# Sliding-window attention in the second block: heads processed in pairs across ScalarE, VectorE and TensorE, with the probability-times-value outputs issued back to back

A Trainium2 kernel in raw Bass, reviewed for correctness before it was run.

## The reference

~~~python
import jax, jax.numpy as jnp
from jax import lax
import numpy as np
D_MODEL = 1024
BATCH = 1
SEQ = 256
DEPTH = 2
D_MIX = D_MODEL
CONV_CH = D_MIX // 2
SGU_CH = D_MIX - CONV_CH
CONV_GROUPS = 8
SGU_HEADS = 4
SGU_HEAD_DIM = SGU_CH // SGU_HEADS
CONV_WIDTH = 31
CHUNK = 128
D_IN = 2 * CONV_CH + 2 * SGU_CH
D_FF = 2816
N_EXPERTS = 8
TOP_K = 2
N_DENSE = (DEPTH + 1) // 2
N_MOE = DEPTH // 2
EPS = 1e-6
def rms_norm(x, g):
    xf = x.astype(jnp.float32)
    y = xf * lax.rsqrt(jnp.mean(xf * xf, axis=-1, keepdims=True) + EPS)
    return (y * g.astype(jnp.float32)).astype(x.dtype)
def group_layer_norm(x, n_groups, g, b):
    shp = x.shape
    xf = x.astype(jnp.float32).reshape(shp[:-1] + (n_groups, shp[-1] // n_groups))
    mu = jnp.mean(xf, axis=-1, keepdims=True)
    var = jnp.mean(jnp.square(xf - mu), axis=-1, keepdims=True)
    y = ((xf - mu) * lax.rsqrt(var + EPS)).reshape(shp)
    return (y * g.astype(jnp.float32) + b.astype(jnp.float32)).astype(x.dtype)
def causal_depthwise_conv(c, w, b):
    y = lax.conv_general_dilated(
        c, w, window_strides=(1,), padding=[(CONV_WIDTH - 1, 0)],
        dimension_numbers=('NWC', 'WIO', 'NWC'), feature_group_count=c.shape[-1])
    return y + b
def hybrid_mixer(h, w_in, conv_w, conv_b, conv_ng, conv_nb, sgu_ng, sgu_nb, sgu_w, sgu_b, w_out):
    B, S, _ = h.shape
    z = jnp.einsum('bsd,de->bse', h, w_in)
    a, gate, u, v = jnp.split(z, [CONV_CH, 2 * CONV_CH, 2 * CONV_CH + SGU_CH], axis=-1)
    c = a * jax.nn.sigmoid(gate)
    c = causal_depthwise_conv(c, conv_w, conv_b)
    c = jax.nn.silu(group_layer_norm(c, CONV_GROUPS, conv_ng, conv_nb))
    u = jax.nn.gelu(u, approximate=False)
    v = group_layer_norm(jax.nn.gelu(v, approximate=False), SGU_HEADS, sgu_ng, sgu_nb)
    n_chunks = S // CHUNK
    vc = v.reshape(B, n_chunks, CHUNK, SGU_HEADS, SGU_HEAD_DIM)
    mask = jnp.tril(jnp.ones((CHUNK, CHUNK), dtype=bool))
    ws = jnp.where(mask[None], sgu_w, jnp.zeros((), sgu_w.dtype))
    sp = jnp.einsum('hts,bnshd->bnthd', ws, vc) + jnp.transpose(sgu_b)[None, None, :, :, None]
    g_out = u * sp.reshape(B, S, SGU_CH)
    y = jnp.concatenate([c, g_out], axis=-1)
    return jnp.einsum('bse,ed->bsd', y, w_out)
def swiglu(h, wg, wu, wd):
    return jnp.einsum('...f,fd->...d', jax.nn.silu(h @ wg) * (h @ wu), wd)
def moe_swiglu(h, router, wg, wu, wd):
    B, S, D = h.shape
    ht = h.reshape(B * S, D)
    logits = jnp.einsum('td,de->te', ht, router).astype(jnp.float32)
    top_vals, top_idx = lax.top_k(logits, TOP_K)
    gates = jax.nn.softmax(top_vals, axis=-1)
    dense_gate = jnp.sum(jax.nn.one_hot(top_idx, N_EXPERTS, dtype=jnp.float32) * gates[..., None], axis=1)
    dense_gate = dense_gate.astype(h.dtype)
    out = jnp.zeros_like(ht)
    for e in range(N_EXPERTS):
        out = out + dense_gate[:, e:e + 1] * swiglu(ht, wg[e], wu[e], wd[e])
    return out.reshape(B, S, D)
def first_inputs(seed: int = 0) -> dict:
    key = jax.random.key(seed)
    ks = jax.random.split(key, 24)
    nrm = lambda k, shp, s: jax.random.normal(k, shp, jnp.float32) * s
    L = DEPTH
    return {
        "x": nrm(ks[0], (BATCH, SEQ, D_MODEL), 1.0),
        "norm_mix": 1.0 + nrm(ks[1], (L, D_MODEL), 0.05),
        "w_in": nrm(ks[2], (L, D_MODEL, D_IN), D_MODEL ** -0.5),
        "conv_w": nrm(ks[3], (L, CONV_WIDTH, 1, CONV_CH), CONV_WIDTH ** -0.5),
        "conv_b": nrm(ks[4], (L, CONV_CH), 0.02),
        "conv_ng": 1.0 + nrm(ks[5], (L, CONV_CH), 0.05),
        "conv_nb": nrm(ks[6], (L, CONV_CH), 0.02),
        "sgu_ng": 1.0 + nrm(ks[7], (L, SGU_CH), 0.05),
        "sgu_nb": nrm(ks[8], (L, SGU_CH), 0.02),
        "sgu_w": nrm(ks[9], (L, SGU_HEADS, CHUNK, CHUNK), CHUNK ** -0.5),
        "sgu_b": 1.0 + nrm(ks[10], (L, SGU_HEADS, CHUNK), 0.1),
        "w_out": nrm(ks[11], (L, D_MIX, D_MODEL), D_MIX ** -0.5),
        "norm_ffn": 1.0 + nrm(ks[12], (L, D_MODEL), 0.05),
        "ffn_wg": nrm(ks[13], (N_DENSE, D_MODEL, D_FF), D_MODEL ** -0.5),
        "ffn_wu": nrm(ks[14], (N_DENSE, D_MODEL, D_FF), D_MODEL ** -0.5),
        "ffn_wd": nrm(ks[15], (N_DENSE, D_FF, D_MODEL), D_FF ** -0.5),
        "moe_router": nrm(ks[16], (N_MOE, D_MODEL, N_EXPERTS), D_MODEL ** -0.5),
        "moe_wg": nrm(ks[17], (N_MOE, N_EXPERTS, D_MODEL, D_FF), D_MODEL ** -0.5),
        "moe_wu": nrm(ks[18], (N_MOE, N_EXPERTS, D_MODEL, D_FF), D_MODEL ** -0.5),
        "moe_wd": nrm(ks[19], (N_MOE, N_EXPERTS, D_FF, D_MODEL), D_FF ** -0.5),
        "norm_final": 1.0 + nrm(ks[20], (D_MODEL,), 0.05),
    }
def first_block(x, norm_mix, w_in, conv_w, conv_b, conv_ng, conv_nb, sgu_ng, sgu_nb, sgu_w, sgu_b,
              w_out, norm_ffn, ffn_wg, ffn_wu, ffn_wd, moe_router, moe_wg, moe_wu, moe_wd, norm_final):
    for l in range(DEPTH):
        h = rms_norm(x, norm_mix[l])
        x = x + hybrid_mixer(h, w_in[l], conv_w[l], conv_b[l], conv_ng[l], conv_nb[l],
                             sgu_ng[l], sgu_nb[l], sgu_w[l], sgu_b[l], w_out[l])
        h = rms_norm(x, norm_ffn[l])
        i = l // 2
        if l % 2 == 0:
            x = x + swiglu(h, ffn_wg[i], ffn_wu[i], ffn_wd[i])
        else:
            x = x + moe_swiglu(h, moe_router[i], moe_wg[i], moe_wu[i], moe_wd[i])
    return rms_norm(x, norm_final)
DEPTH_2 = 1
N_META = 16
BLOCK = 128
PAD = BLOCK - N_META
HEAD_DIM = 64
SB_HEADS = 8
SB_WIDTH = SB_HEADS * HEAD_DIM
SWA_Q_HEADS = 16
SWA_KV_HEADS = 2
SWA_GROUP = SWA_Q_HEADS // SWA_KV_HEADS
SWA_WIDTH = SWA_Q_HEADS * HEAD_DIM
SWA_KV_WIDTH = SWA_KV_HEADS * HEAD_DIM
WINDOW = 128
ROPE_THETA = 10000.0
RMS_EPS = 1e-6
SPLITS = (SB_WIDTH, SB_WIDTH, SB_WIDTH, SWA_WIDTH, SWA_KV_WIDTH, SWA_KV_WIDTH, SB_WIDTH, SWA_WIDTH, D_MODEL, D_MODEL)
IN_COLS = sum(SPLITS)
def rms_norm_2(x, g):
    xf = x.astype(jnp.float32)
    y = xf * lax.rsqrt(jnp.mean(xf * xf, axis=-1, keepdims=True) + RMS_EPS)
    return (y * g.astype(jnp.float32)).astype(x.dtype)
def rope(x, pos):
    half = HEAD_DIM // 2
    inv = ROPE_THETA ** (-jnp.arange(half, dtype=jnp.float32) / half)
    ang = pos.astype(jnp.float32)[:, None] * inv[None, :]
    cos = jnp.cos(ang)[None, :, None, :]
    sin = jnp.sin(ang)[None, :, None, :]
    x1 = x[..., :half].astype(jnp.float32)
    x2 = x[..., half:].astype(jnp.float32)
    out = jnp.concatenate([x1 * cos - x2 * sin, x2 * cos + x1 * sin], axis=-1)
    return out.astype(x.dtype)
def stick_breaking_attention(q, k, v, valid):
    B, L, H, d = q.shape
    scale = d ** -0.5
    outs = []
    for blk in range(L // BLOCK):
        q0 = blk * BLOCK
        end = q0 + BLOCK
        z = jnp.einsum('bqhd,bkhd->bhqk', q[:, q0:end], k[:, :end],
                       preferred_element_type=jnp.float32) * scale
        t = q0 + jnp.arange(BLOCK)
        s = jnp.arange(end)
        mask = (s[None, :] < t[:, None]) & valid[None, :end]
        log_beta = jax.nn.log_sigmoid(z)
        log_1m = jnp.where(mask, log_beta - z, 0.0)
        rev = lax.cumsum(log_1m, axis=3, reverse=True)
        suffix = jnp.concatenate([rev[..., 1:], jnp.zeros_like(rev[..., :1])], axis=-1)
        w = jnp.where(mask, jnp.exp(log_beta + suffix), 0.0)
        outs.append(jnp.einsum('bhqk,bkhd->bqhd', w.astype(v.dtype), v[:, :end]))
    return jnp.concatenate(outs, axis=1)
def sliding_window_sink_attention(q, k, v, sinks, valid):
    B, L, Hq, d = q.shape
    nb = L // BLOCK
    scale = d ** -0.5
    qb = q.reshape(B, nb, BLOCK, SWA_KV_HEADS, SWA_GROUP, d)
    def band(t):
        tb = t.reshape(B, nb, BLOCK, SWA_KV_HEADS, d)
        prev = jnp.pad(tb[:, :-1], ((0, 0), (1, 0), (0, 0), (0, 0), (0, 0)))
        return jnp.concatenate([prev, tb], axis=2)
    kb, vb = band(k), band(v)
    vblk = valid.reshape(nb, BLOCK)
    kvalid = jnp.concatenate([jnp.pad(vblk[:-1], ((1, 0), (0, 0)), constant_values=False), vblk], axis=1)
    scores = jnp.einsum('bnqhgd,bnkhd->bnhgqk', qb, kb,
                        preferred_element_type=jnp.float32) * scale
    diff = (BLOCK + jnp.arange(BLOCK))[:, None] - jnp.arange(2 * BLOCK)[None, :]
    mask = ((diff >= 0) & (diff < WINDOW))[None] & kvalid[:, None, :]
    scores = jnp.where(mask[None, :, None, None], scores, -jnp.inf)
    sink = sinks.astype(jnp.float32).reshape(SWA_KV_HEADS, SWA_GROUP)[None, None, :, :, None, None]
    sink = jnp.broadcast_to(sink, scores.shape[:-1] + (1,))
    probs = jax.nn.softmax(jnp.concatenate([scores, sink], axis=-1), axis=-1)[..., :-1]
    o = jnp.einsum('bnhgqk,bnkhd->bnqhgd', probs.astype(v.dtype), vb)
    return o.reshape(B, L, Hq * d)
def second_inputs(seed: int = 0) -> dict:
    key = jax.random.key(seed)
    ks = jax.random.split(key, 10)
    f32 = jnp.float32
    x = jax.random.normal(ks[0], (BATCH, SEQ, D_MODEL), f32)
    meta_tokens = jax.random.normal(ks[1], (N_META, D_MODEL), f32)
    norm_gain = 1.0 + 0.02 * jax.random.normal(ks[2], (DEPTH_2, D_MODEL), f32)
    w_in = jax.random.normal(ks[3], (DEPTH_2, D_MODEL, IN_COLS), f32) * D_MODEL ** -0.5
    w_branch_sb = jax.random.normal(ks[4], (DEPTH_2, SB_WIDTH, D_MODEL), f32) * SB_WIDTH ** -0.5
    w_branch_swa = jax.random.normal(ks[5], (DEPTH_2, SWA_WIDTH, D_MODEL), f32) * SWA_WIDTH ** -0.5
    w_out = jax.random.normal(ks[6], (DEPTH_2, D_MODEL, D_MODEL), f32) * D_MODEL ** -0.5
    attn_sinks = jax.random.normal(ks[7], (DEPTH_2, SWA_Q_HEADS), f32)
    final_norm_gain = 1.0 + 0.02 * jax.random.normal(ks[8], (D_MODEL,), f32)
    return {"x": x, "meta_tokens": meta_tokens, "norm_gain": norm_gain, "w_in": w_in,
            "w_branch_sb": w_branch_sb, "w_branch_swa": w_branch_swa, "w_out": w_out,
            "attn_sinks": attn_sinks, "final_norm_gain": final_norm_gain}
def second_block(x, meta_tokens, norm_gain, w_in, w_branch_sb, w_branch_swa, w_out, attn_sinks, final_norm_gain):
    B = x.shape[0]
    meta = jnp.broadcast_to(meta_tokens[None].astype(x.dtype), (B, N_META, D_MODEL))
    pad = jnp.zeros((B, PAD, D_MODEL), x.dtype)
    h = jnp.concatenate([pad, meta, x], axis=1)
    L = h.shape[1]
    idx = jnp.arange(L)
    valid = idx >= PAD
    pos = idx - PAD
    offsets = [int(o) for o in np.cumsum(SPLITS)[:-1]]
    for l in range(DEPTH_2):
        xn = rms_norm_2(h, norm_gain[l])
        proj = xn @ w_in[l]
        sb_q, sb_k, sb_v, sw_q, sw_k, sw_v, sb_z, sw_z, g_sb, g_sw = jnp.split(proj, offsets, axis=-1)
        o_sb = stick_breaking_attention(sb_q.reshape(B, L, SB_HEADS, HEAD_DIM),
                                        sb_k.reshape(B, L, SB_HEADS, HEAD_DIM),
                                        sb_v.reshape(B, L, SB_HEADS, HEAD_DIM), valid).reshape(B, L, SB_WIDTH)
        q = rope(sw_q.reshape(B, L, SWA_Q_HEADS, HEAD_DIM), pos)
        k = rope(sw_k.reshape(B, L, SWA_KV_HEADS, HEAD_DIM), pos)
        o_sw = sliding_window_sink_attention(q, k, sw_v.reshape(B, L, SWA_KV_HEADS, HEAD_DIM),
                                             attn_sinks[l], valid)
        y_sb = (o_sb * jax.nn.silu(sb_z)) @ w_branch_sb[l]
        y_sw = (o_sw * jax.nn.silu(sw_z)) @ w_branch_swa[l]
        merged = jax.nn.sigmoid(g_sb) * y_sb + jax.nn.sigmoid(g_sw) * y_sw
        h = h + merged @ w_out[l]
    return rms_norm_2(h, final_norm_gain)[:, BLOCK:]
def setup_inputs(seed=0):
    out = dict(first_inputs(seed))
    for name, value in second_inputs(seed + 1).items():
        if name != "x":
            out[name + "_2"] = value
    return out
def reference(
    x, norm_mix, w_in, conv_w, conv_b, conv_ng, conv_nb, sgu_ng, sgu_nb, sgu_w, sgu_b, w_out,
    norm_ffn, ffn_wg, ffn_wu, ffn_wd, moe_router, moe_wg, moe_wu, moe_wd, norm_final,
    meta_tokens_2, norm_gain_2, w_in_2, w_branch_sb_2, w_branch_swa_2, w_out_2, attn_sinks_2,
    final_norm_gain_2,
):
    x = first_block(
        x, norm_mix, w_in, conv_w, conv_b, conv_ng, conv_nb, sgu_ng, sgu_nb, sgu_w, sgu_b,
        w_out, norm_ffn, ffn_wg, ffn_wu, ffn_wd, moe_router, moe_wg, moe_wu, moe_wd, norm_final,
    )
    return second_block(
        x, meta_tokens_2, norm_gain_2, w_in_2, w_branch_sb_2, w_branch_swa_2, w_out_2,
        attn_sinks_2, final_norm_gain_2,
    )
_drawn_inputs = setup_inputs
def setup_inputs(seed=0):
    import zlib
    import numpy as np
    out = dict(_drawn_inputs(seed))
    spreads = {}
    factors = {'conv_nb': 3.478,
     'sgu_nb': 3.863,
     'norm_gain_2': 7.977,
     'attn_sinks_2': 8.0,
     'final_norm_gain_2': 2.707}
    for name, (base, spread) in spreads.items():
        noise = np.random.default_rng([zlib.crc32(name.encode()), seed]).standard_normal(out[name].shape)
        drawn = base * np.exp(spread * noise) if base else spread * noise
        out[name] = __import__('jax').numpy.asarray(drawn.astype(out[name].dtype))
    for name, factor in factors.items():
        out[name] = (out[name] * factor).astype(out[name].dtype)
    return out
~~~

## The kernel before

This version passed the check below.

Parts that the change does not touch are left out, as marked.

~~~python
import numpy as np
import concourse.bass as bass
from concourse import mybir
F32 = mybir.dt.float32
F32R = mybir.dt.float32r
BF16 = mybir.dt.bfloat16
I32 = mybir.dt.int32
ALU = mybir.AluOpType
ACT = mybir.ActivationFunctionType
AX = mybir.AxisListType
P = 128
T = 256
NB = T // P
D = 1024
KT = D // P
CC = 512
CT = CC // P
ZC = 4 * CC
TAPS = 31
SH = 4
FF = 2816
FT = FF // P
NE = 8
EPS = 1e-6
CAP = 96
STRIP = 32
STRIPS, TOKS = P // STRIP, CAP // STRIP
EXTRA = (2 * T) // (CAP + 1)
ITEMS = NE + EXTRA
NEG = -1e30
RAWS, SPLITS = 4, 3
RAWSB = 3
SLOT = 3072
MIX_CHUNKS = 12
FFN_CHUNKS = 24
TW = 352
QUADS, STEPS = 4, 8
STACK = T + 4 * (STEPS - 1)
STACK_COL = 16 + 2 * TAPS
WIDE = (384, 320)
PIECE0 = STRIPS * WIDE[0]
PIECE_TILES = tuple(w // STRIP for w in WIDE)
ESLOTS = 8
DOWN_N = D // STRIPS
LAST_COL = 7
LAYER_CHUNKS = MIX_CHUNKS + FFN_CHUNKS
MOE0 = LAYER_CHUNKS + MIX_CHUNKS
SLOTB = 2048
BCH_IN, BCH_SB, BCH_SW, BCH_OUT = 25, 2, 4, 4
META = 16
HD = 64
SBH, SWH, KVH = 8, 16, 2
SBW = SBH * HD
SWW = SWH * HD
KVW = KVH * HD
O_SBQ, O_SBK, O_SBV, O_SWQ = 0, 512, 1024, 1536
O_SWK, O_SWV, O_SBZ, O_SWZ = 2560, 2688, 2816, 3328
O_GSB, O_GSW = 4352, 5376
W2 = 512
TM = T + META
def constants():
    i = np.arange(P)
    ident = np.eye(P)
    iota = np.tile(i[None, :], (P, 1))
# ... lines 65 to 78 left out
    earlier = np.tile((e[None, :] < e[:, None]).astype(float).reshape(1, -1), (P, 1))
    masks_b = np.where(np.concatenate([before, np.ones((P, P))], 1) > 0, 0x3F80, 0).astype(np.uint16).view(np.float32)
    route = np.concatenate([masks_b, earlier.astype(np.float32), np.tile(e[None, :], (P, 1)).astype(np.float32)], 1)
# ... lines 82 to 101 left out
def model_program(nc, a, out):
# ... lines 103 to 106 left out
    def place(name, shape, dt, cursor=None):
        cur = at if cursor is None else cursor
        t = nc.alloc_sbuf_tensor_at(name, list(shape), dt, offset=cur[0])
        cur[0] += nbytes(shape, dt)
# ... lines 111 to 191 left out
    GAIN_BANKS = (2, 3)
# ... lines 193 to 214 left out
    xs, ys = (nc.dram_tensor(name, (ITEMS * CAP * STRIPS, DOWN_N), F32, kind="Internal").ap() for name in ("xs", "ys"))
# ... lines 216 to 304 left out
    ps = nc.alloc_psum_tensor("ps", [P, 8, 512], F32)
    TP = (4, 5)
    DOWN = (6, 7, 0, 1)
    def f(t):
        return t.bitcast(F32)
    def sem(name):
        return nc.alloc_semaphore(name)
# ... lines 312 to 331 left out
    GAINED, STREAM = 16, 22
# ... lines 333 to 360 left out
    PAIR = (0, 1)
    STACKED = (2, 3)
    CONV_STEPS = len(PAIR) * TAPS
    TILE_FILLS = 6
    MIX_LOADS = 11
    CENTRED_BANKS, VAR_BANK, SPREAD_BANKS = (2, 3), 1, (4, 5)
    HC = CC // 2
    GATHER_BANKS = (4, 5, 6)
    OUT_ROWS = (4, 6, 0, 2)
# ... lines 370 to 398 left out
    DOWN_TILES = ((0, 1, 2), (3, 4, 5), (6, 7, 8), (9, 10, 11), (12, 13, 14), (15, 16, 17), (18, 19), (20, 21))
    LEAD = ESLOTS + 2
    def is_first(i):
        return isinstance(i, int) and i == 0
    def home(first, j):
        if not first or j < ESLOTS:
            return ering, j % ESLOTS
        if j < LEAD:
# ... lines 407 to 471 left out
    def row_product(hT, lT, tiles, s, acc_of, blocks, first, last, rings=None, done=None):
        hr, lr = rings or (high, low)
        wh, wl = (slot_view(r, s, len(tiles), D) for r in (hr, lr))
        def products(n, t, b):
# ... lines 476 to 479 left out
            return mm
        if done is not None:
            for b in range(blocks):
                for n, t in enumerate(tiles):
# ... lines 484 to 491 left out
    LAST_BANKS = ((2, 3, 4, 5), (0, 1, 6, 7))
    PARTS = 2 * TOKS
    FREED, MULTS, TURNS = 3, 6, 6
    Y_ISSUE = (2, 7, 12, 16)
    NORMS = 7
# ... lines 497 to 506 left out
    sc_filled, max_made, prob_made, den_made = sem("sc_filled"), sem("max_made"), sem("prob_made"), sem("den_made")
    pt_filled, pt_act, pt_dve, pv_done, swo_made = (
        sem("pt_filled"), sem("pt_act"), sem("pt_dve"), sem("pv_done"), sem("swo_made"))
    silu2_made, gsig_made, swz_made, sbz_made = sem("silu2_made"), sem("gsig_made"), sem("swz_made"), sem("sbz_made")
    prob_scaled, ot_hi, ot_lo = sem("prob_scaled"), sem("ot_hi"), sem("ot_lo")
# ... lines 512 to 514 left out
    def angle(n, which):
        first = 2 * P + 2 * HD * n + HD * which
        return csec[:, first:first + HD]
    V, KV, Q0, Q1, ZB, Z0, Z1, B0, B1, G0, G1 = range(11)
    TILE_CHUNKS = ((0, 1), (6,), (7, 8), (9, 10), (11, 12), (13, 14), (15, 16), (17, 18), (19, 20), (21, 22), (23, 24))
    COLUMN = {0: O_SBV, 2: O_SBK, 4: O_SBQ, 6: O_SWK, 7: O_SWQ, 9: O_SWQ + W2, 11: O_SBZ, 13: O_SWZ, 15: O_SWZ + W2,
              17: O_GSB, 19: O_GSB + W2, 21: O_GSW, 23: O_GSW + W2}
    FILL = (4, 5)
    V_BANKS = (6, 7, 0, 1)
    EXPS = 5
    K_BANKS, Q_BANKS = (0, 1, 2, 3), (4, 5, 6, 7)
    SB_BANK, SB_META = (0, 6), (2, 3)
    PT_BANK, PV_BANK = 6, 7
    SB_OUT = (6, 7, 2, 3)
    SW_OUT = (0, 1, 4, 5)
# ... lines 530 to 586 left out
    def second_scalar(act, n_items, prepare, norm_std, xt_high, finish):
        steps = [0]
        def step(ins):
            steps[0] += 1
            ins.then_inc(act_steps, 1)
            act.wait_ge(act_steps, steps[0])
        def high2(c):
            if c < SPLITS:
                act.wait_ge(w_used, chunk(n_items, 0) - (5, 4, 4)[c])
# ... lines 596 to 598 left out
            nc.scalar.activation(highb[:, c % SPLITS, :], rawb[:, c % RAWSB, :], ACT.Copy).then_inc(bhi_made, 1)
        def read(n, b, func=ACT.Copy):
            pair = {ZB: lambda: z_sb[:, 2 * b:2 * b + 2, :], Z0: lambda: z_sw[:, 2 * b:2 * b + 2, :],
                    Z1: lambda: z_sw[:, 4 + 2 * b:6 + 2 * b, :], B0: lambda: gsig[:, 0, 2 * b:2 * b + 2, :],
                    B1: lambda: gsig[:, 0, 4 + 2 * b:6 + 2 * b, :], G0: lambda: gsig[:, 1, 2 * b:2 * b + 2, :],
                    G1: lambda: gsig[:, 1, 4 + 2 * b:6 + 2 * b, :]}
            if n in pair:
# ... lines 606 to 650 left out
        def query_fill(n):
            act.wait_ge(qk_filled, n + 2)
            nc.scalar.activation(swqT[:, 2 * n:2 * n + 2, :], ps[:, 2 - n % 2, :].rearrange("p (t n) -> p t n", t=2), ACT.Copy,
                                 scale=HD ** -0.5).then_inc(qk_act, 1)
        def sw_exp(h):
            u, keys = h % 2, keys_seen(half_step(h)[0])
            act.wait_ge(max_made, 6 * h + 6)
# ... lines 658 to 662 left out
            nc.scalar.activation(esink[:, u, :], esink[:, u, :], ACT.Exp).then_inc(prob_made, 1)
        def pt_first(h):
            act.wait_ge(pt_filled, 2 * h + 1)
            if h >= 2:
# ... lines 667 to 674 left out
        def merged_high(j):
            act.wait_ge(merged_made, 4 + j + 1)
            nc.scalar.activation(yT_hi[:, 2 * j:2 * j + 2, :], merged[:, 2 * j:2 * j + 2, :], ACT.Copy).then_inc(xt_hi, 1)
        high2(0)
        act.wait_ge(w_used, chunk(n_items, 0) - 8)
        nc.scalar.activation(xTm_hi[:, :, T:TM], f(mT_hi[:, :, :]), ACT.Copy).then_inc(mt_split, 1)
        high2(1)
        finish(n_items, last=True)
        prepare(ACT.Sqrt)
        high2(2)
        for b in range(NB):
            junk, rows = ps[:, 4:6, :], lambda t: t[:, b, :].rearrange("p (h n) -> p h n", h=2)
            act.wait_ge(moe_added, 2 * b + 2)
            nc.scalar.activation(junk, rows(x), ACT.Square, accum_out=first_sum[:, b:b + 1]).then_inc(sumsq_made[b], 1)
            act.wait_ge(sumsq_made[b], 5)
            step(nc.scalar.activation(first_sum[:, 2 + b:3 + b], first_sum[:, b:b + 1], ACT.Identity, bias=first_sum[:, 6:7], scale=EPS / D))
            act.wait_ge(xn_made, GAINED + b + 1)
            nc.scalar.activation(junk, rows(xn), ACT.Square, accum_out=sumsq[:, b:b + 1]).then_inc(sumsq_made[b], 1)
            act.wait_ge(sumsq_made[b], 6)
            nc.scalar.activation(std[:, b:b + 1], sumsq[:, b:b + 1], ACT.Sqrt, bias=first_sum[:, 2 + b:3 + b], scale=1.0 / D).then_inc(std_made, 1)
        xt_high(4, 0, V_BANKS)
        xt_high(4, 1, V_BANKS)
        for b in range(NB):
            nc.scalar.activation(first_sum[:, 4 + b:5 + b], first_sum[:, b:b + 1], ACT.Sqrt, bias=eps[:, 0:1], scale=1.0 / D).then_inc(std_made, 1)
        nc.scalar.preload_act_table_set("natural_log_exp_and_others")
        high2(3)
        read(V, 0)
        high2(4)
        read(V, 1)
        high2(5)
        key_tile(0)
        key_tile(1)
        key_tile(2)
        high2(6)
        key_tile(3)
        high2(7)
        query_tile(0)
        query_tile(1)
        query_tile(2)
        high2(8)
        query_tile(3)
        sb_log(0)
        m_high(0)
        read(KV, 0)
        nc.scalar.activation(meta_v[0:META, SBW:], ps[0:META, FILL[0], 2 * KVW:4 * KVW], ACT.Copy).then_inc(mv_read, 1)
        read(KV, 1)
        high2(9)
        sb_log(1)
        high2(10)
        sb_weights(0)
        m_high(1)
        read(Q0, 0)
        read(Q0, 1)
        high2(11)
        sb_weights(1)
        sb_log(2)
        m_high(2)
        high2(12)
        read(Q1, 0)
        read(Q1, 1)
        high2(13)
        sb_weights(2)
        sb_log(3)
        m_high(3)
        high2(14)
        read(ZB, 0)
        read(ZB, 1)
        high2(15)
        sb_weights(3)
        query_fill(0)
        high2(16)
        query_fill(2)
        read(Z0, 0)
        read(Z0, 1)
        high2(17)
        sw_exp(0)
        sw_exp(1)
        high2(18)
        pt_first(0)
        for h in range(1, 7):
            n = (Z1, B0, B1)[h // 2] if h % 2 else None
            if n is not None:
                read(n, 0)
            sw_exp(h + 1)
            pt_first(h)
            if n is not None:
                read(n, 1)
            high2(18 + h)
        for b in range(NB):
            part = z_sw[:, :, b * P:b * P + P]
            nc.scalar.activation(part, part, ACT.Silu).then_inc(silu2_made, 1)
        nc.scalar.activation(z_sb[:, :, :], z_sb[:, :, :], ACT.Silu).then_inc(silu2_made, 1)
        read(G0, 0)
        read(G0, 1)
        pt_first(7)
        sb_high()
        high2(25)
        sw_high(0)
        high2(26)
        nc.scalar.activation(gsig[:, 0, :, :], gsig[:, 0, :, :], ACT.Sigmoid).then_inc(gsig_made, 1)
        nc.scalar.activation(gsig[:, 1, 0:4, :], gsig[:, 1, 0:4, :], ACT.Sigmoid).then_inc(gsig_made, 1)
        read(G1, 0, ACT.Sigmoid)
        read(G1, 1, ACT.Sigmoid)
        sw_high(1)
        for c in range(27, 33):
            high2(c)
        merged_high(0)
        merged_high(1)
        high2(33)
        merged_high(2)
        merged_high(3)
        high2(34)
        prepare(ACT.Sqrt)
        act.wait_ge(x2_made, 2)
        norm_std(6, 0)
        part = rden[:, 0, 0:2]
        for half in range(2):
            act.wait_ge(x2_made, 3 + half)
            step(nc.scalar.activation(xn[:, 1, half * 512:half * 512 + 512], x[:, 1, half * 512:half * 512 + 512], ACT.Square,
                                      accum_out=part[:, half:half + 1]))
            if half == 0:
                step(nc.scalar.activation(sumsq[:, 1:2], part[:, 0:1], ACT.Identity, bias=eps[:, 0:1], scale=1.0 / D))
        nc.scalar.activation(std[:, 1:2], part[:, 1:2], ACT.Sqrt, bias=sumsq[:, 1:2], scale=1.0 / D).then_inc(std_made, 1)
    def second_vector(dve, n_items, step, norm_apply, apply_both, stream_norm, xt_low, add_last_item):
        def low2(c):
            if c < SPLITS:
                dve.wait_ge(w_used, chunk(n_items, 0) - (3, 2, 2)[c])
            dve.wait_ge(bhi_made, c + 1)
            nc.vector.tensor_tensor(lowb[:, c % SPLITS, :], rawb[:, c % RAWSB, :], f(highb[:, c % SPLITS, :]),
                                    ALU.subtract).then_inc(blo_made, 1)
        def rotate(rows, src, heads, n):
            half = HD // 2
            v3 = src.rearrange("p (h d) -> p h d", h=heads)
            tmp = rtmp[0:rows, 0:heads * HD].rearrange("p (h d) -> p h d", h=heads)
            c, sn = (angle(n, k)[0:rows, :].rearrange("p (o d) -> p o d", o=1) for k in (0, 1))
            nc.vector.tensor_tensor(tmp[:, :, 0:half], v3[:, :, half:HD], sn[:, :, 0:half].to_broadcast([rows, heads, half]), ALU.mult)
            step(nc.vector.tensor_tensor(tmp[:, :, half:HD], v3[:, :, 0:half], sn[:, :, half:HD].to_broadcast([rows, heads, half]), ALU.mult))
            step(nc.vector.tensor_tensor(v3, v3, c.to_broadcast([rows, heads, HD]), ALU.mult))
            return nc.vector.tensor_tensor(v3, v3, tmp, ALU.add)
        def twice(target, src):
            return nc.vector.tensor_copy(target.rearrange("p (g u d) -> p g u d", g=KVH, u=2),
                                         src.rearrange("p (g o d) -> p g o d", g=KVH, o=1)
                                         .to_broadcast([target.shape[0], KVH, 2, HD]))
        def rope_keys():
            dve.wait_ge(second_landed, 48)
            dve.wait_ge(mv_read, 2)
            step(rotate(META, meta_v[0:META, SBW:SBW + KVW], KVH, 2))
            twice(swkm[:, :], meta_v[0:META, SBW:SBW + KVW]).then_inc(rope_made, 1)
            dve.wait_ge(tile_read, 4)
            for b in range(NB):
                step(rotate(P, qkv[:, b, SWW:SWW + KVW], KVH, b))
                twice(swkk[:, b, :], qkv[:, b, SWW:SWW + KVW]).then_inc(rope_made, 1)
        def rope_queries(n):
            dve.wait_ge(tile_read, 2 * n + 2)
            for b in range(NB):
# ... lines 830 to 848 left out
        def query_fill(n):
            dve.wait_ge(qk_filled, n + 2)
            nc.vector.tensor_scalar(swqT[:, 2 * n:2 * n + 2, :], ps[:, 2 - n % 2, :].rearrange("p (t n) -> p t n", t=2),
                                    HD ** -0.5, None, ALU.mult).then_inc(qk_dve, 1)
        def sw_max(h):
            u, s = h % 2, scores_bank(h)
            b, g, half = half_step(h)
# ... lines 856 to 870 left out
            nc.vector.tensor_tensor(esink[:, u, :], own, mx[:, u, :], ALU.subtract).then_inc(max_made, 1)
        def sw_den(h):
            u = h % 2
            dve.wait_ge(prob_made, EXPS * (h + 1))
# ... lines 875 to 878 left out
            nc.vector.tensor_tensor(prob[:, u, :, keys], prob[:, u, :, keys],
                                    rden[:, h, :].rearrange("p (n o) -> p n o", o=1).to_broadcast([P, 4, T - keys.start]),
                                    ALU.mult).then_inc(prob_scaled, 1)
        def pt_second(h):
            dve.wait_ge(pt_filled, 2 * h + 2)
            if h >= 2:
                dve.wait_ge(pv_done, h - 1)
            nc.vector.tensor_copy(pt[:, 2 * (h % 2) + 1, :], ps[:, PT_BANK, :]).then_inc(pt_dve, 1)
        def sw_read(h):
            u = h % 2
            b, g, half = half_step(h)
            first = W2 * g + 4 * HD * half
            dve.wait_ge(pv_done, h + 1)
            nc.vector.tensor_copy(qkv[:, b, first:first + 4 * HD], ps[:, PV_BANK, u * 4 * HD:(u + 1) * 4 * HD]).then_inc(swo_made, 1)
        def sw_gate(b):
            dve.wait_ge(silu2_made, b + 1)
            dve.wait_ge(swo_made, 4 * b + 4)
            nc.vector.tensor_tensor(by_head(b), by_head(b), z_sw[:, :, b * P:b * P + P], ALU.mult).then_inc(swz_made, 1)
        def sw_low(b):
            dve.wait_ge(ot_hi, b + 2)
            nc.vector.tensor_tensor(osT_lo[:, :, b * P:b * P + P], by_head(b), f(osT_hi[:, :, b * P:b * P + P]),
                                    ALU.subtract).then_inc(ot_lo, 1)
        def sb_low():
            dve.wait_ge(ot_hi, 1)
            nc.vector.tensor_tensor(sbT_lo[:, :, :], osb[:, :, :], f(sbT_hi[:, :, :]), ALU.subtract).then_inc(ot_lo, 1)
        def merged_low(j):
            dve.wait_ge(xt_hi, 20 + j + 1)
            nc.vector.tensor_tensor(yT_lo[:, 2 * j:2 * j + 2, :], merged[:, 2 * j:2 * j + 2, :], f(yT_hi[:, 2 * j:2 * j + 2, :]),
                                    ALU.subtract).then_inc(xt_lo, 1)
        low2(0)
        nc.vector.tensor_copy(xTm_lo[:, :, T:TM], f(mT_lo[:, :, :])).then_inc(mt_split, 1)
        low2(1)
        add_last_item()
        nc.vector.memset(one[:, :], 1.0).then_inc(region_free, 1)
        apply_both(0)
        apply_both(1)
        xt_low(4, 0, V_BANKS)
        xt_low(4, 1, V_BANKS)
        low2(2)
        stream_norm(0)
        stream_norm(1)
        nc.vector.memset(sb_xm[:, :, :], 0.0)
        step(nc.vector.memset(meta_v[:, :], 0.0))
        dve.wait_ge(mv_filled, 1)
        nc.vector.tensor_copy(meta_v[0:META, 0:SBW], ps[0:META, 3, :]).then_inc(mv_read, 1)
        for c in range(3, 9):
            low2(c)
        sb_m(0)
        m_low(0)
        rope_keys()
        low2(9)
        sb_m(1)
        low2(10)
        m_low(1)
        rope_queries(Q0)
        sb_read(0)
        low2(11)
        sb_m(2)
        m_low(2)
        sb_read(1)
        low2(12)
        rope_queries(Q1)
        low2(13)
        sb_m(3)
        m_low(3)
        sb_read(2)
        low2(14)
        low2(15)
        keys_fill()
        sb_read(3)
        query_fill(1)
        low2(16)
        query_fill(3)
        sw_max(0)
        sw_max(1)
        sw_den(0)
        low2(17)
        sw_den(1)
        for h in range(6):
            pt_second(h)
            sw_max(h + 2)
            low2(18 + h)
            sw_den(h + 2)
            sw_read(h)
        low2(24)
        pt_second(6)
        sw_gate(0)
        dve.wait_ge(silu2_made, 3)
        nc.vector.tensor_tensor(osb[:, :, :], osb[:, :, :], z_sb[:, :, :], ALU.mult).then_inc(sbz_made, 1)
        sw_read(6)
        pt_second(7)
        sb_low()
        low2(25)
        sw_read(7)
        sw_gate(1)
        sw_low(0)
        low2(26)
        sw_low(1)
        low2(27)
        for j in range(4):
            dve.wait_ge(bw_used, BCH_IN + BCH_SB)
            dve.wait_ge(gsig_made, 1)
            part = slice(2 * j, 2 * j + 2)
            nc.vector.tensor_tensor(merged[:, part, :], ps[:, SB_OUT[j], :].rearrange("p (t n) -> p t n", t=2), gsig[:, 0, part, :],
                                    ALU.mult).then_inc(merged_made, 1)
        for c in range(28, 32):
            low2(c)
        def add_branch(j):
            part = slice(2 * j, 2 * j + 2)
            g2 = gsig[:, 1, part, :]
            if j < 3:
                dve.wait_ge(y_ready, j + 1)
            else:
                dve.wait_ge(bw_used, BCH_IN + BCH_SB + BCH_SW)
            dve.wait_ge(gsig_made, 2)
            dve.wait_ge(tile_read, 22)
            step(nc.vector.tensor_tensor(g2, ps[:, SW_OUT[j], :].rearrange("p (t n) -> p t n", t=2), g2, ALU.mult))
            nc.vector.tensor_tensor(merged[:, part, :], merged[:, part, :], g2, ALU.add).then_inc(merged_made, 1)
        add_branch(0)
        merged_low(0)
        add_branch(1)
        merged_low(1)
        add_branch(2)
        low2(32)
        merged_low(2)
        add_branch(3)
        merged_low(3)
        low2(33)
        low2(34)
        def add_last(b):
            for half in range(2):
                part = x[:, b, half * 512:half * 512 + 512]
                if b == 0:
                    dve.wait_ge(acc_ready, 8)
                else:
                    dve.wait_ge(out_half, half + 1)
                nc.vector.tensor_tensor(part, part, ps[:, SB_OUT[2 * b + half], :], ALU.add).then_inc(x2_made, 1)
        add_last(0)
        norm_apply(6, xn, 0)
        add_last(1)
        norm_apply(6, xn, 1)
    def second_tensor(pe, n_items, norm_transposes, last_item):
        mmx = dict(skip_group_check=True)
        def wide(c, rows=4, width=W2):
            return tuple(slot_view(r, c % SPLITS, rows, width) for r in (highb, lowb))
        def meta_values(c, bank, first, rows, width):
            pe.wait_ge(blo_made, c + 1)
            wh, wl = wide(c, rows, width)
            for k in range(rows):
                kt = 4 * (c % 2) + k if rows == 4 else k
                mm = three(ps[0:META, bank, first:first + width], xTm_hi[:, kt, T:TM], xTm_lo[:, kt, T:TM], wh[:, k, :], wl[:, k, :],
                           kt == 0, kt == KT - 1)
            return mm
        def meta_high(c):
            pe.wait_ge(bhi_made, c + 1)
            wh, _ = wide(c)
            for k in range(4):
                kt = 4 * c + k
                nc.tensor.matmul(ps[0:META, 3, 0:W2], xTm_hi[:, kt, T:TM], wh[:, k, :], start=kt == 0, stop=False)
                nc.tensor.matmul(ps[0:META, 3, 0:W2], xTm_lo[:, kt, T:TM], wh[:, k, :], start=False, stop=False)
        def meta_low(c):
# ... lines 1040 to 1064 left out
        def fill(c):
            half_fill(c, 0)
            half_fill(c, 1)
        def half_fill(c, b):
            n = tile_of(c)
            first, last = c == TILE_CHUNKS[n][0], c == TILE_CHUNKS[n][-1]
# ... lines 1071 to 1098 left out
        def columns(c, banks, width):
            pe.wait_ge(blo_made, c + 1)
            wh, wl = wide(c)
            for t in range(4):
                if not c % 2 and banks[t] in FILL:
                    pe.wait_ge(tile_read, FILL.index(banks[t]) + 1)
                for k in range(4):
# ... lines 1106 to 1161 left out
            for r, rows, chans in strips:
                nc.tensor.matmul(ps[rows, SB_BANK[u], P:T], sbv[:, 1, chans], sb_x[:, u, r, T:3 * P], start=False, stop=False, **mmx)
            for r, rows, chans in strips:
                mm = nc.tensor.matmul(ps[rows, SB_BANK[u], 0:T], meta_v[:, chans], sb_xm[:, u, r * T:r * T + T], start=False, stop=True, **mmx)
            mm.then_inc(sbo_filled, 1)
        def key_transposes():
            pe.wait_ge(rope_made, 3)
            pe.wait_ge(sbo_made, 3)
            for t in range(KVH):
                nc.tensor.transpose(ps[:, 0, T + t * META:T + t * META + META], swkm[:, t * P:t * P + P], ident[0:META, 0:META])
            for t in range(KVH):
                for b in range(NB):
                    mm = nc.tensor.transpose(ps[:, 1, (2 * t + b) * P:(2 * t + b + 1) * P], swkk[:, b, t * P:t * P + P], ident)
            mm.then_inc(qk_filled, 1)
        def query_transposes(n):
            if n == 1:
                pe.wait_ge(qk_dve, 2)
            elif n == 2:
                pe.wait_ge(qk_act, 1)
            elif n == 3:
                pe.wait_ge(qk_dve, 3)
            pe.wait_ge(rope_q, 2 * (n // 2) + 2)
            for t in range(2):
                for b in range(NB):
                    first = (2 * n + t) * P
                    mm = nc.tensor.transpose(ps[:, 2 - n % 2, (2 * t + b) * P:(2 * t + b + 1) * P], qkv[:, b, first:first + P], ident)
            mm.then_inc(qk_filled, 1)
        def sw_scores(h):
            b, g, half = half_step(h)
            s = scores_bank(h)
            if h == 0:
                pe.wait_ge(qk_act, 2)
                pe.wait_ge(qk_dve, 4)
            elif h == 1:
                pe.wait_ge(sb_w_made, 8)
            else:
                pe.wait_ge(max_made, 6 * (h - 2) + 4)
            for pair in range(2):
                tile, c = 4 * g + 2 * half + pair, pair * T
                queries = [(slice(64 * r, 64 * r + 64), swqT[64 * r:64 * r + 64, tile, b * P:b * P + P]) for r in range(2)]
                if b == 0:
                    for r, (rows, qT) in enumerate(queries):
                        nc.tensor.matmul(ps[:, s + r, c + P - META:c + P], qT, swkT[rows, g, T:TM], start=True, stop=True, **mmx)
                    for r, (rows, qT) in enumerate(queries):
                        mm = nc.tensor.matmul(ps[:, s + r, c + P:c + T], qT, swkT[rows, g, 0:P], start=True, stop=True, **mmx)
                else:
                    for r, (rows, qT) in enumerate(queries):
                        mm = nc.tensor.matmul(ps[:, s + r, c:c + T], qT, swkT[rows, g, 0:T], start=True, stop=True, **mmx)
            mm.then_inc(sc_filled, 1)
        def pt_fill(h, second):
            if second:
                pe.wait_ge(pt_act, h + 1)
            elif h:
                pe.wait_ge(pt_dve, h)
            else:
                pe.wait_ge(sbo_made, 4)
            pe.wait_ge(prob_scaled, h + 1)
            for n in range(2):
                for kb in range(2):
                    first = keys_seen(half_step(h)[0]).start if kb == 0 else P
                    mm = nc.tensor.transpose(ps[0:(kb + 1) * P - first, PT_BANK, (2 * n + kb) * P:(2 * n + kb + 1) * P],
                                             prob[:, h % 2, 2 * second + n, first:kb * P + P], ident)
            mm.then_inc(pt_filled, 1)
        def sw_output(h):
            b, g, half = half_step(h)
            pe.wait_ge(pt_act, h + 1)
            pe.wait_ge(pt_dve, h + 1)
            if h:
                pe.wait_ge(swo_made, h)
            else:
                pe.wait_ge(sb_w_made, 8)
            vc, mc = SWW + KVW + HD * g, SBW + KVW + HD * g
            slots = slice(2 * (h % 2), 2 * (h % 2) + 2)
            first = (h % 2) * 4 * HD
            values = (meta_v[0:META, mc:mc + HD] if b == 0 else qkv[:, 0, vc:vc + HD], qkv[:, b, vc:vc + HD])
            for kb in range(2):
                rows = slice(0, META if b == 0 and kb == 0 else P)
                for r in range(2):
                    cols = slice((2 * r + kb) * P, (2 * r + kb) * P + P)
                    mm = nc.tensor.matmul(ps[HD * r:HD * r + HD, PV_BANK, first:first + 4 * HD].rearrange("p (u n) -> p u n", u=2),
                                          values[kb], pt[rows, slots, cols], start=kb == 0, stop=kb == 1, **mmx)
            mm.then_inc(pv_done, 1)
        def branch_chunk(c, tiles, hT, lT, banks, first, done=None):
            wh, wl = wide(c, 2, D)
            for m in range(KT):
                o, chans = ps[:, banks[m // 2], m % 2 * T:m % 2 * T + T], slice(m * P, m * P + P)
                for n, t in enumerate(tiles):
                    nc.tensor.matmul(o, wh[:, n, chans], hT[:, t, :], start=first and n == 0 and m % 2 == 0, stop=False, **mmx)
                    nc.tensor.matmul(o, wh[:, n, chans], lT[:, t, :], start=False, stop=False, **mmx)
                    mm = nc.tensor.matmul(o, wl[:, n, chans], hT[:, t, :], start=False, stop=False, **mmx)
                if done is not None and m % 2 and m < KT - 1:
                    mm.then_inc(done, 1)
            return mm
        last_item()
        pe.wait_ge(mt_split, 4)
        pe.wait_ge(moe_added, 1)
        meta_high(0)
        meta_high(1)
        meta_low(0)
        norm_transposes(5, 4, 0, V_BANKS)
        meta_low(1).then_inc(mv_filled, 1)
        norm_transposes(5, 4, 1, V_BANKS)
        values()
        pe.wait_ge(mv_read, 1)
        columns(2, K_BANKS, TM)
        columns(3, K_BANKS, TM)
        columns(4, Q_BANKS, T)
        columns(5, Q_BANKS, T)
        sb_scores(0)
        keys_values()
        sb_scores(1)
        fill(7)
        sb_suffix(0)
        fill(8)
        sb_output(0)
        sb_suffix(1)
        half_fill(9, 0)
        sb_scores(2)
        half_fill(9, 1)
        sb_output(1)
        fill(10)
        sb_suffix(2)
        sb_scores(3)
        fill(11)
        sb_output(2)
        fill(12)
        sb_suffix(3)
        key_transposes()
        query_transposes(0)
        fill(13)
        sb_output(3)
        query_transposes(1)
        query_transposes(2)
        query_transposes(3)
        fill(14)
        sw_scores(0)
        sw_scores(1)
        fill(15)
        for h in range(8):
            if h + 2 < 8:
                sw_scores(h + 2)
            pt_fill(h, 0)
            half_fill(16 + h, 0)
            pt_fill(h, 1)
            half_fill(16 + h, 1)
            sw_output(h)
        fill(24)
        pe.wait_ge(ot_lo, 1)
        pe.wait_ge(swo_made, 8)
        for n in range(BCH_SB):
            c = BCH_IN + n
            pe.wait_ge(blo_made, c + 1)
            branch_chunk(c, (2 * n, 2 * n + 1), sbT_hi, sbT_lo, SB_OUT, n == 0).then_inc(bw_used, 1)
        pe.wait_ge(ot_lo, 3)
        pe.wait_ge(tile_read, 22)
        for n in range(BCH_SW):
            c = BCH_IN + BCH_SB + n
            pe.wait_ge(blo_made, c + 1)
            branch_chunk(c, (2 * n, 2 * n + 1), osT_hi, osT_lo, SW_OUT, n == 0, y_ready if n == BCH_SW - 1 else None).then_inc(bw_used, 1)
        c0 = CHUNKS2 - BCH_OUT
        def out_products(c, n, b, half):
            wh, wl = wide(c, 2, D)
            t = 2 * (c - c0) + n
            cols = slice(half * 512, half * 512 + 512)
            return three(ps[:, SB_OUT[2 * b + half], :], yT_hi[:, t, b * P:b * P + P], yT_lo[:, t, b * P:b * P + P],
                         wh[:, n, cols], wl[:, n, cols], t == 0, t == KT - 1)
        pe.wait_ge(merged_made, 4)
        for c in (c0, c0 + 1):
            pe.wait_ge(blo_made, c + 1)
            pe.wait_ge(xt_lo, 20 + c - c0 + 1)
            for b in range(NB):
                for n in range(2):
                    for half in range(2):
                        mm = out_products(c, n, b, half)
            mm.then_inc(bw_used, 1)
        for c in (c0 + 2, c0 + 3):
            pe.wait_ge(blo_made, c + 1)
            pe.wait_ge(xt_lo, 20 + c - c0 + 1)
            for n in range(2):
                for half in range(2):
                    mm = out_products(c, n, 0, half)
        mm.then_inc(acc_ready, 1)
        for half in range(2):
            for c in (c0 + 2, c0 + 3):
                for n in range(2):
                    mm = out_products(c, n, 1, half)
            mm.then_inc(out_half, 1)
    DENSE_AFTER = {2: (0,), 4: (1,), 6: (2, 3), 8: (4,), 10: (5,), 12: (6, 7), 14: (8,), 16: (9, 10)}
    def dense_free(q):
        return -(-(-(-TW * (q - 3) // P)) // 2)
    def dense_transposes(pe, j):
        for m in DENSE_AFTER.get(j, ()):
            pe.wait_ge(mult_made, 2 * (-(-(2 * m + 2) * P // TW)))
            if m >= 2:
                pe.wait_ge(ht_lo, m - 1)
            for kk in range(2):
                t = (2 * m + kk) % (4 * TW // P)
                for b in range(NB):
                    mm = nc.tensor.transpose(ps[:, TP[m % 2], (2 * kk + b) * P:(2 * kk + b + 1) * P],
                                             h[:, b, t * P:t * P + P], ident)
            mm.then_inc(ht_filled, 1)
    with nc.Block() as block:
        @block.sync
        def _(sp):
            for b in range(NB):
                sp.dma_start(x[:, b, :], a["x"][0, b * P:b * P + P, :]).then_inc(x_landed[b], 16)
            sp.dma_start(small[:, :], a["c_small"]).then_inc(small_landed, 16)
            c = 0
            for l in range(2):
                for j in range(MIX_CHUNKS):
                    load(sp, c, mixer_source(l, j))
                    if c == 0:
                        sp.dma_start(xm[:, :], a["meta_tokens_2"]).then_inc(meta_landed, 16)
# ... lines 1375 to 1391 left out
            def load_item(i, e, last=False):
                for j in range(FFN_CHUNKS):
                    if j == 12 and not last:
                        load_tokens(i)
                    after = j - ESLOTS + 1
# ... lines 1397 to 1511 left out
        def _(act):
# ... lines 1513 to 1536 left out
            def norm(n, between=None):
# ... lines 1538 to 1540 left out
                xt_high(n, 1)
                if between is not None:
                    between()
            def mixer(l):
# ... lines 1545 to 1676 left out
            def item(i):
                if not isinstance(i, int):
                    finish(i)
                for piece in range(2):
# ... lines 1681 to 1687 left out
            def finish(i, last=False):
# ... lines 1689 to 1696 left out
                nc.scalar.activation(eo[:, 2, :], ps[:, 7, 0:DOWN_N], ACT.Copy).then_inc(eo_made, 1)
                if not last:
                    act.wait_ge(eo_made, 2 * i)
                    act.dma_start(ys_v[i - 1, :, :, :], eo[:, :, :]).then_inc(eo_landed, 16)
# ... lines 1701 to 2090 left out
        def _(pe):
# ... lines 2092 to 2428 left out
            def item(i, last=False):
                first = is_first(i)
                for j in range(16):
                    if j == 0 and not first:
                        pe.wait_ge(tp_freed, FREED * i)
                    if j == 12 and first:
# ... lines 2435 to 2493 left out
_INS = ["x", "norm_mix", "w_in", "conv_w", "conv_b", "conv_ng", "conv_nb", "sgu_ng", "sgu_nb", "sgu_w", "sgu_b", "w_out",
# ... lines 2495 to 2497 left out
def kernel(**inputs):
# ... lines 2499 to 2504 left out
    for name, value in named.items():
        arrays[f"in_{name}"] = value
        given[name] = nc.dram_tensor(f"in_{name}", value.shape, mybir.dt.from_np(value.dtype), kind="ExternalInput").ap()
    out = nc.dram_tensor("out_x", (1, T, D), F32, kind="ExternalOutput").ap()
# ... lines 2509 to 2512 left out
~~~

## The change

The eight sliding-window steps are regrouped into four pairs. TensorE issues two score products up front, then both steps' transposes interleaved with projection half-fills, and then both value products together. ScalarE and VectorE are reordered to match: gate-tile reads go to the head of each pair and the two output reads follow both transposed copies. The wait in `sw_output` is loosened from `h` to `h - 1`, so each half of the value bank waits only for its own last reader and TensorE need not stop between the two products.

~~~diff
--- before.py
+++ after.py
@@ -750,17 +750,18 @@
         sw_exp(0)
         sw_exp(1)
         high2(18)
         pt_first(0)
-        for h in range(1, 7):
-            n = (Z1, B0, B1)[h // 2] if h % 2 else None
-            if n is not None:
-                read(n, 0)
-            sw_exp(h + 1)
-            pt_first(h)
-            if n is not None:
-                read(n, 1)
-            high2(18 + h)
+        for h in range(0, 6, 2):
+            n = (Z1, B0, B1)[h // 2]
+            read(n, 0)
+            read(n, 1)
+            sw_exp(h + 2)
+            pt_first(h + 1)
+            high2(19 + h)
+            sw_exp(h + 3)
+            pt_first(h + 2)
+            high2(20 + h)
         for b in range(NB):
             part = z_sw[:, :, b * P:b * P + P]
             nc.scalar.activation(part, part, ACT.Silu).then_inc(silu2_made, 1)
         nc.scalar.activation(z_sb[:, :, :], z_sb[:, :, :], ACT.Silu).then_inc(silu2_made, 1)
@@ -953,23 +954,28 @@
         sw_max(1)
         sw_den(0)
         low2(17)
         sw_den(1)
-        for h in range(6):
+        for h in range(0, 6, 2):
             pt_second(h)
             sw_max(h + 2)
             low2(18 + h)
             sw_den(h + 2)
+            pt_second(h + 1)
+            sw_max(h + 3)
+            low2(19 + h)
             sw_read(h)
+            sw_read(h + 1)
+            sw_den(h + 3)
         low2(24)
         pt_second(6)
         sw_gate(0)
         dve.wait_ge(silu2_made, 3)
         nc.vector.tensor_tensor(osb[:, :, :], osb[:, :, :], z_sb[:, :, :], ALU.mult).then_inc(sbz_made, 1)
-        sw_read(6)
         pt_second(7)
         sb_low()
         low2(25)
+        sw_read(6)
         sw_read(7)
         sw_gate(1)
         sw_low(0)
         low2(26)
@@ -1225,10 +1231,10 @@
         def sw_output(h):
             b, g, half = half_step(h)
             pe.wait_ge(pt_act, h + 1)
             pe.wait_ge(pt_dve, h + 1)
-            if h:
-                pe.wait_ge(swo_made, h)
+            if h > 1:
+                pe.wait_ge(swo_made, h - 1)
             else:
                 pe.wait_ge(sb_w_made, 8)
             vc, mc = SWW + KVW + HD * g, SBW + KVW + HD * g
             slots = slice(2 * (h % 2), 2 * (h % 2) + 2)
@@ -1296,16 +1302,19 @@
         fill(14)
         sw_scores(0)
         sw_scores(1)
         fill(15)
-        for h in range(8):
-            if h + 2 < 8:
-                sw_scores(h + 2)
-            pt_fill(h, 0)
-            half_fill(16 + h, 0)
-            pt_fill(h, 1)
-            half_fill(16 + h, 1)
-            sw_output(h)
+        for h0 in range(0, 8, 2):
+            if h0 + 2 < 8:
+                sw_scores(h0 + 2)
+                sw_scores(h0 + 3)
+            for h in (h0, h0 + 1):
+                pt_fill(h, 0)
+                half_fill(16 + h, 0)
+                pt_fill(h, 1)
+                half_fill(16 + h, 1)
+            sw_output(h0)
+            sw_output(h0 + 1)
         fill(24)
         pe.wait_ge(ot_lo, 1)
         pe.wait_ge(swo_made, 8)
         for n in range(BCH_SB):
~~~

## The check

The check is the build for the chip, then a run in the instruction-level simulator with its race detector on. The run must end, and the outputs must be finite and agree with the reference within bounds. The ways it can end:

A. it passes
B. a data race: two accesses to the same memory (SBUF, PSUM or DRAM) that nothing orders, a PSUM bank conflict among them
C. a semaphore race: a wait that different increments can meet, or an increment or clear that is not ordered with a wait and can change what the wait sees
D. deadlock or hang: instructions wait on each other for ever, whether the build finds the cycle, the simulator stops, or the run times out
E. NaN or inf turns up in an output or on the way
F. wrong values: finite, but they differ from the reference by more than the check allows
G. a read of memory that was never written or still holds another tile's data, or an access out of bounds
H. the build refuses the kernel: no space, an operand or instruction that the hardware rules do not allow, or a check of the builder such as low-precision accumulation
I. the chip stops the program with an error

## The review, before the run

**Deadlock, traced by pair.**
- `sw_scores(3)` needs `max_made` 10, which `sw_max(0)` and `sw_max(1)` supply before the loop.
- `pt_fill(1, 1)` needs `pt_act` 2. ScalarE reaches `pt_first(1)` after both Z1 reads and `sw_exp(2)`. The reads need `half_fill(16, 1)`, which TensorE has passed. `sw_exp(2)` needs `max_made` 18 from `sw_max(2)`, which needs only `pt_second(0)` and the third score fill.
- `sw_output(1)` needs `pt_dve` 2. `pt_second(1)` stands before `sw_read(0)` on VectorE, so there is no cycle.
- `sw_den(3)` now follows both reads. It needs `sw_exp(3)`, and `high2(19)` in front of that needs chunk 16 used, which is true.
- Pairs 2 and 4 repeat this with shifted counts.
- In the last pair `sw_read(6)` moves behind `pt_second(7)`, and `sw_output(6)` now follows `pt_fill(7, 1)`.
- `pt_first(7)` needs `pv_done` 6, which `sw_output(5)` gives.

**Counts.** `max_made` (6 per step), `prob_made` (5), `pt_filled` (2), `pv_done` and `swo_made` (1 each) keep their order and totals. `tile_read` keeps its order too: b 0 then b 1, tile by tile. `high2` still covers chunks 19 to 24 and `low2` 18 to 24.

**SBUF reuse.**
- `prob[:, u]` is rewritten by `sw_max(h + 2)`, after `pt_second(h)` has waited for both transposes. Safe.
- `esink` and `mx`: `sw_den(h + 1)` still precedes `sw_max(h + 3)` on VectorE. Safe.
- `pt` slots: a copy for step h waits `pv_done >= h - 1`, so `sw_output(h - 2)` has finished. Safe.
- `sw_read` writes the query columns of `qkv`; the value columns lie beyond `SWW`. Safe.
- `z_sw` and `gsig` still pass through a TensorE wait on `tile_read` before their in-place activations.

**PSUM.** Score banks wait on `max_made`, bank 6 alternates on `pt_act` and `pt_dve`, and fill banks 4 and 5 wait per tile.

Bank 7 is the exception. Step h uses half `h % 2` of `PV_BANK`, 256 fp32 columns of the same 2 KiB bank. The old wait, `swo_made >= h`, kept TensorE out of the bank until every earlier read was over. The new one is `pe.wait_ge(swo_made, h - 1)`.

For h = 3, TensorE waits for `swo_made` 2, `pt_act` 4 and `pt_dve` 4, then writes columns 256 to 511. VectorE runs `pt_second(3)`, `sw_max(5)`, `low2(21)`, then `sw_read(2)`, which waits only `pv_done >= 3`. That count comes from `sw_output(2)` and does not include `sw_output(3)`.

Nothing else orders the two. `low2(21)` depends on `high2(21)`, which needs chunk 18 used, and that precedes `sw_output(2)`. So TensorE's write and VectorE's read of one bank, over all 128 partitions, are unordered. The same holds for pairs (0, 1), (4, 5) and (6, 7).

The bytes are disjoint: each half waits for its own reader, and `start=True` in one half clears written-bits, not the finished data of the other. Values should therefore be right. The Trainium skill's PSUM page says a collision goes by bank and 32-partition quadrant, disjoint columns included, and tells authors to guard by bank. The visible part of the kernel keeps to that elsewhere. The old full wait, despite alternating halves, looks like that guard.

The open question is whether the detector judges PSUM by bank or by byte. By time alone VectorE often arrives late, after a max pass and a 2048-column subtraction, so a detector that needs real overlap might stay quiet.

**Numerics.** Operands, dtypes and accumulation order within each product are unchanged.

The least trusted place is the loosened wait in `sw_output` together with `sw_read`'s unchanged `dve.wait_ge(pv_done, h + 1)`.

A 32%, B 59%, C 2%, D 3%, E 0.5%, F 1.5%, G 1%, H 0.5%, I 0.5%

Forecast: B.

## The result

The version failed with a data race.

~~~text
PsumBankConflict: PSUM bank conflict (core 0): DVE READ(ps) and the earlier PE WRITE(ps) both use PSUM bank 7, partitions 0-31, and nothing orders them: the earlier instruction is PE instruction #8425 and engine DVE is only synchronized with PE instructions through #8424. Two engines may not access one 2048-byte PSUM bank within the same 32-partition quadrant at the same time, reads included and whether or not their bytes overlap (here partitions 0-63 on PE and 0-127 on DVE): the bank is one single-ported RAM per partition and the hardware does not arbitrate. On trn2 the NEFF runs to completion and NRT reports TRAINIUM_NC_ERROR_TYPE_PSUM_COLLISION (NRT_EXEC_COMPLETED_WITH_ERR, code 1004), a colliding read can return corrupted data and a colliding Activation or DVE write is mostly dropped; measured for every pairing of a PE write, an Activation read or write and a DVE read or write in one block, clean across quadrants and across banks. Order the two with a semaphore wait, or put them on different banks. (neuron-cc's scheduler fences such pairs, in a pass concourse does not run; Tile serializes the accesses to each PSUM bank.)
Prior Instruction I-13717 :  PE Matmult wait:S[sb_w_made]>=8 out=[dt.float32@ps_set+3840:[[4096, 64], [1, 256]]] in=[dt.float32@pt_169_set+1024:[[2048, 16], [512, 2], [1, 128]], dt.float32@meta_v_156_set+640:[[768, 16], [1, 64]]] start_tensor_calc=True stop_tensor_calc=False tile_size=(32, 64) tile_position=(0, 0) 
Current Instruction I-3684 : DVE TensorCopy wait:S[pv_done]>=1 out=[dt.float32@qkv_155_set:[[2560, 128], [1, 256]]] in=[dt.float32@ps_set+3584:[[4096, 128], [1, 256]]]  update:S[swo_made]++1
Prior Instruction Traceback:
  File 
~~~

## The repair

A later version passed the same check. Against the failing version:

~~~diff
--- before.py
+++ after.py
@@ -883,19 +883,19 @@
         def pt_second(h):
             dve.wait_ge(pt_filled, 2 * h + 2)
             if h >= 2:
                 dve.wait_ge(pv_done, h - 1)
             nc.vector.tensor_copy(pt[:, 2 * (h % 2) + 1, :], ps[:, PT_BANK, :]).then_inc(pt_dve, 1)
         def sw_read(h):
             u = h % 2
             b, g, half = half_step(h)
             first = W2 * g + 4 * HD * half
-            dve.wait_ge(pv_done, h + 1)
+            dve.wait_ge(pv_done, h // 2 * 2 + 2)
             nc.vector.tensor_copy(qkv[:, b, first:first + 4 * HD], ps[:, PV_BANK, u * 4 * HD:(u + 1) * 4 * HD]).then_inc(swo_made, 1)
         def sw_gate(b):
             dve.wait_ge(silu2_made, b + 1)
             dve.wait_ge(swo_made, 4 * b + 4)
             nc.vector.tensor_tensor(by_head(b), by_head(b), z_sw[:, :, b * P:b * P + P], ALU.mult).then_inc(swz_made, 1)
         def sw_low(b):
             dve.wait_ge(ot_hi, b + 2)
             nc.vector.tensor_tensor(osT_lo[:, :, b * P:b * P + P], by_head(b), f(osT_hi[:, :, b * P:b * P + P]),
                                     ALU.subtract).then_inc(ot_lo, 1)
@@ -1227,19 +1227,19 @@
                     first = keys_seen(half_step(h)[0]).start if kb == 0 else P
                     mm = nc.tensor.transpose(ps[0:(kb + 1) * P - first, PT_BANK, (2 * n + kb) * P:(2 * n + kb + 1) * P],
                                              prob[:, h % 2, 2 * second + n, first:kb * P + P], ident)
             mm.then_inc(pt_filled, 1)
         def sw_output(h):
             b, g, half = half_step(h)
             pe.wait_ge(pt_act, h + 1)
             pe.wait_ge(pt_dve, h + 1)
             if h > 1:
-                pe.wait_ge(swo_made, h - 1)
+                pe.wait_ge(swo_made, h // 2 * 2)
             else:
                 pe.wait_ge(sb_w_made, 8)
             vc, mc = SWW + KVW + HD * g, SBW + KVW + HD * g
             slots = slice(2 * (h % 2), 2 * (h % 2) + 2)
             first = (h % 2) * 4 * HD
             values = (meta_v[0:META, mc:mc + HD] if b == 0 else qkv[:, 0, vc:vc + HD], qkv[:, b, vc:vc + HD])
             for kb in range(2):
                 rows = slice(0, META if b == 0 and kb == 0 else P)
                 for r in range(2):
~~~

## Which parts matter

Each of these was run through the same check:

- only the part of the repair at lines 892 to 892 (from `dve.wait_ge(pv_done, h + 1)`) of the failing version: passed the check
- only the part of the repair at lines 1236 to 1236 (from `pe.wait_ge(swo_made, h - 1)`) of the failing version: failed with a data race, as before

## Why

**The two accesses.** The tool names a TensorE matmul and a VectorE copy, both on bank 7, the kernel's `PV_BANK`. The offsets in the message identify the steps.
- Bank 7 starts at element 7 × 512 = 3584. The matmul writes 256 columns from 3840, the second half, so its step is odd.
- Its wait is `sb_w_made>=8`, the `else` branch of `sw_output`, which after `if h > 1:` serves steps 0 and 1. The step is therefore 1.
- It writes partitions 0 to 63 with `start_tensor_calc=True`, so it is the first matmul of `sw_output(1)`.
- The copy reads 256 columns from 3584 on 128 partitions after `pv_done>=1`. That is `sw_read(0)`.

**Why nothing orders them.** `sw_output(0)` puts its `pv_done` increment on its last matmul. `sw_read(0)` waits for 1, so VectorE is ordered behind that matmul and no further. The message agrees: VectorE is synchronized through #8424, and the conflicting write is #8425.

The change issues `sw_output(h0)` and `sw_output(h0 + 1)` back to back. Step 1 no longer waits on `swo_made` at all. Its `pt_dve` wait of 2 is met by `pt_second(1)`, which precedes `sw_read(0)` in VectorE's order, and its `pt_act` wait of 2 by `pt_first(1)` on ScalarE. So TensorE may write one half of the bank while VectorE reads the other.

In the version before, `sw_output(1)` waited for `swo_made` 1, which is `sw_read(0)`. That wait guarded the whole bank, although the two steps use separate halves. The loosened waits protect bytes only, and the rule goes by bank and quadrant.

Pairs (2, 3), (4, 5) and (6, 7) have the same shape. Step 3 waits for `swo_made` 2, which does not include `sw_read(2)`. The run shows only the first report.

**The repair.** The line that cures it is `dve.wait_ge(pv_done, h // 2 * 2 + 2)` in `sw_read`. The counts are 2, 2, 4, 4, 6, 6, 8, 8, so neither read of a pair starts before both products of that pair are complete. This part alone passed. It is a real ordering between the two engines.

It does not deadlock, because both reads stand after `pt_second(h + 1)` on VectorE. The second product needs that copy and nothing later from VectorE. In the last pair `sw_read(6)` stands after `pt_second(7)`.

The other line, `pe.wait_ge(swo_made, h // 2 * 2)`, failed alone with a data race, as before. It leaves step 1 untouched, and for the odd steps above 1 it gives the failing version's number: 2, 4, 6. It raises only steps 2, 4 and 6, from 1, 3, 5 to 2, 4, 6, so that a new pair waits for both reads of the pair before.

In the present order that is already implied. `sw_output(2)` waits for `pt_dve` 3, which comes from `pt_second(2)`, and that follows `sw_read(1)` in VectorE's queue. The same holds for steps 4 and 6. The passing run without this line agrees. The line states the dependency openly, but the fix does not rest on it.

**Not settled.** The message says that nothing orders the two accesses and that the write was the earlier one. It does not say whether they overlapped in simulated time. No run shows whether the later pairs would have been reported in their turn, nor whether the regrouping still saves time once each read waits for two products.

## On a chip

It can do harm on a chip whenever the matmul and the copy really meet in time: the Trainium skill's PSUM page reports that a matmul racing a VectorE copy on one bank and quadrant raises `PSUM_COLLISION`, ends with status 1004 and mostly gives the reader wrong data, disjoint columns included. The tool message names the same error and says that a colliding read can return corrupted data, whether or not the bytes overlap. Whether these two instructions would overlap on a chip was not run.

## The review in hindsight

The forecast was right. The deciding step set the new `pe.wait_ge(swo_made, h - 1)` against the unchanged `pv_done` count in `sw_read`, then judged bank 7 as a bank although the halves are disjoint. It named pair (0, 1), the one reported.

Two points are weaker than they look. The worked example is step 3, so the review does not say that step 1 now falls into the `else` branch and has no `swo_made` wait at all, which is the plainest form of the fault.

It also leaves the crossing between pairs unexamined. The `swo_made` wait of `sw_output(2)` is 1, which does not include `sw_read(1)`. That place is safe through `pt_dve` and VectorE's order, as the run with the `pv_done` line alone supports, but the review closes it with no line.

The sentence "Values should therefore be right" fits disjoint bytes in simulation. On a chip a colliding read can return wrong data, so it should have carried that limit.

## What to carry to other kernels

When a wait on a half-used PSUM bank is loosened so that each half waits only for its own reader, check the bank as a whole: every access by one engine against every other engine's read or write in the same 32-partition quadrant, whatever the columns. Follow the first trips through any changed condition, since a shifted bound such as `h > 1` can leave one trip with no guard.
